# A change to a kernel

A Trainium2 kernel in raw Bass. Each change is traced through the code before it is run; then its result is given, and at the end why.

## The inputs

From the reference program:

~~~python
D_MODEL = 1024
BATCH = 1
SEQ = 1024
DEPTH = 1
D_MIX = D_MODEL
D_SSM = D_MIX // 2
SSM_GROUP = 16
N_SSM_GROUPS = D_SSM // SSM_GROUP
SSM_STATE = 64
N_DIR = 2
DT_MIN = 1e-3
DT_MAX = 1e-1
N_HEADS = 8
QK_NOPE_DIM = 64
QK_ROPE_DIM = 32
V_HEAD_DIM = 64
D_ATTN = N_HEADS * V_HEAD_DIM
Q_LORA_RANK = 256
KV_LORA_RANK = 128
ROPE_THETA = 10000.0
Q_BLOCK = 128
D_IN = D_SSM + Q_LORA_RANK + KV_LORA_RANK + QK_ROPE_DIM
N_EXPERTS = 64
TOP_K = 6
N_EXPERT_GROUPS = 8
TOPK_GROUPS = 4
D_EXPERT = 256
N_SHARED = 1
ROUTED_SCALE = 2.5
EXPERT_BLOCK = 128
DEEPNORM_ALPHA = (2 * DEPTH) ** 0.25
DEEPNORM_BETA = (8 * DEPTH) ** -0.25
LN_EPS = 1e-5
RMS_EPS = 1e-6
kernel_name = "hybrid_s5_mla_moe_deepnorm_encoder"
~~~

The reference program's inputs, by name, type and shape:

~~~text
x: float32 [1, 1024, 1024]
w_in: float32 [1, 1024, 928]
lam_re: float32 [1, 2, 32, 64]
lam_im: float32 [1, 2, 32, 64]
log_dt: float32 [1, 2, 32]
b_re: float32 [1, 2, 32, 64, 16]
b_im: float32 [1, 2, 32, 64, 16]
c_re: float32 [1, 2, 32, 16, 64]
c_im: float32 [1, 2, 32, 16, 64]
d_skip: float32 [1, 512]
w_glu: float32 [1, 512, 512]
b_glu: float32 [1, 512]
q_norm_g: float32 [1, 256]
w_uq: float32 [1, 256, 768]
kv_norm_g: float32 [1, 128]
w_ukv: float32 [1, 128, 1024]
w_o: float32 [1, 1024, 1024]
ln1_g: float32 [1, 1024]
ln1_b: float32 [1, 1024]
w_router: float32 [1, 1024, 64]
router_bias: float32 [1, 64]
we_gate: float32 [1, 64, 1024, 256]
we_up: float32 [1, 64, 1024, 256]
we_down: float32 [1, 64, 256, 1024]
ws_gate: float32 [1, 1024, 256]
ws_up: float32 [1, 1024, 256]
ws_down: float32 [1, 256, 1024]
ln2_g: float32 [1, 1024]
ln2_b: float32 [1, 1024]
~~~

## The kernel

This version passes the check below. Parts that the changes do not touch are left out, as marked.

~~~python
import math
from contextlib import ExitStack
import concourse.bass as bass
from concourse import mybir
f32 = mybir.dt.float32
i32 = mybir.dt.int32
u32 = mybir.dt.uint32
ALU = mybir.AluOpType
ACT = mybir.ActivationFunctionType
AX = mybir.AxisListType
P = 128
D = 1024
SEQ = 1024
T = 8
# ... lines 15 to 18 left out
CH = 16
N = 64
Q_RANK = 256
KV_RANK = 128
HEADS = 8
NOPE = 64
ROPE = 32
DQ = NOPE + ROPE
# ... lines 27 to 52 left out
    def sb(name, shape, dt):
        return ctx.enter_context(nc.sbuf_tensor(f"{stage}_{name}", shape, dt, side=side))
    def ps(name, shape):
        return ctx.enter_context(nc.psum_tensor(f"{stage}_{name}", shape, f32))
    def sem(name):
        held.append(nc.alloc_semaphore(name=f"{stage}_{name}"))
        return held[-1]
# ... lines 60 to 68 left out
        self.w_in, self.lam_re, self.lam_im, self.log_dt = [given[n] for n in ("w_in", "lam_re", "lam_im", "log_dt")]
        self.b_re, self.b_im, self.c_re, self.c_im = [given[n] for n in ("b_re", "b_im", "c_re", "c_im")]
        self.d_skip, self.w_glu, self.b_glu, self.q_norm_g = [given[n] for n in ("d_skip", "w_glu", "b_glu", "q_norm_g")]
        self.w_uq, self.kv_norm_g, self.w_ukv, self.w_o = [given[n] for n in ("w_uq", "kv_norm_g", "w_ukv", "w_o")]
# ... lines 73 to 75 left out
        self.consts, self.out = [given[n] for n in ("consts", "out")]
class Chain:
    def __init__(self, eng, sem, base=0):
        self.eng, self.sem, self.base, self.n = eng, sem, base, 0
    def link(self, ins):
        self.n += 1
        ins.then_inc(self.sem, 1)
        self.eng.wait_ge(self.sem, self.base + self.n)
C_ID, C_TRI, C_ONE, C_CHUNK, C_CHUNKR, C_COS, C_SIN, C_E, C_E128, C_TOK, C_PART, C_SGN, C_QUAD, C_END = [
    0, 128, 256, 384, 512, 640, 768, 896, 960, 1024, 1032, 1033, 1036, 1037]
def constants():
    import numpy as np
    c = np.zeros((P, C_END), np.float32)
    p = np.arange(P)
    c[:, C_ID:C_ID + P] = np.eye(P)
# ... lines 91 to 94 left out
    inv = (np.float32(10000.0) ** (-np.arange(0, ROPE, 2, dtype=np.float32) / np.float32(ROPE))).astype(np.float32)
    pos = (T * p[:, None] + np.arange(T)[None, :]).astype(np.float32)
    ang = (pos[:, :, None] * inv[None, None, :]).astype(np.float32).astype(np.float64)
    c[:, C_COS:C_COS + P] = np.cos(ang).reshape(P, P)
    c[:, C_SIN:C_SIN + P] = np.sin(ang).reshape(P, P)
    c[:, C_E:C_E + N_EXPERTS] = np.arange(N_EXPERTS)[None, :]
    c[:, C_E128:C_E128 + N_EXPERTS] = P * np.arange(N_EXPERTS)[None, :]
    c[:, C_TOK:C_TOK + T] = p[:, None] + P * np.arange(T)[None, :]
    c[:, C_PART] = p
    c[:, C_QUAD] = p // QD
# ... lines 105 to 111 stand in the diff
    k.const = const
    k.ident = const[:, C_ID:C_ID + P]
    k.tri = const[:, C_TRI:C_TRI + P]
    k.ones = const[:, C_ONE:C_ONE + P]
    k.iota_e = const[:, C_E:C_E + N_EXPERTS]
    k.iota_e128 = const[:, C_E128:C_E128 + N_EXPERTS]
    k.tok = const[:, C_TOK:C_TOK + T]
    k.cos = const[:, C_COS:C_COS + P].rearrange("p (t f) -> p t f", t=T)
    k.sin = const[:, C_SIN:C_SIN + P].rearrange("p (t f) -> p t f", t=T)
    k.chunk = const[:, C_CHUNK:C_CHUNK + NC]
    k.chunkr = const[:, C_CHUNKR:C_CHUNKR + NC]
    k.sgn = const[:, C_SGN:C_SGN + 1]
    k.sgn2pi = const[:, C_SGN + 1:C_SGN + 2]
    k.half_pi = const[:, C_SGN + 2:C_SGN + 3]
    k.part = const[:, C_PART:C_PART + 1]
    k.quad = const[:, C_QUAD:C_QUAD + 1]
# ... lines 128 to 138 left out
    k.u_d = nc.dram_tensor("u_d", (D_SSM, SEQ), f32).ap()
    k.ys_d = nc.dram_tensor("ys_d", (D_SSM, SEQ), f32).ap()
    k.expert_d = nc.dram_tensor("expert_d", (P,), i32).ap()
def phases(nc, dve, k, ch, b, u, d, turns, rounded):
# ... lines 143 to 146 left out
    nc.vector.tensor_tensor(fr, fr, rounded, ALU.subtract).then_inc(k.ph_done, 1)
# ... lines 148 to 151 left out
def turn_phases(nc, act, k, b, u):
    act.wait_ge(k.abs_done, b + 1)
# ... lines 154 to 160 stand in the diff
    C1, C2 = 6.28125, TWO_PI - 6.28125
    PI = 3.1415925
    NCV = Q_RANK + KV_RANK + ROPE
    with ExitStack() as ctx:
        sb, ps, sem = makers(nc, ctx, "proj", k.held)
# ... lines 166 to 172 stand in the diff
        rms = sb("rms", [P, 2, T], f32)
        gq = sb("gq", [P, 2], f32)
        gkv = sb("gkv", [P, 1], f32)
        p_x = ps("p_x", [P, 2, KD, P])
# ... lines 177 to 183 stand in the diff
        c_done, c_read, sq_done, ms_done, rms_done = sem("c_done"), sem("c_read"), sem("sq_done"), sem("ms_done"), sem("rms_done")
        u_done, u_read, scaled, c_turned, cT_read, own = sem("u_done"), sem("u_read"), sem("scaled"), sem("c_turned"), sem("cT_read"), sem("own")
        lr = sb("lr", [DG, P], f32)
        li = sb("li", [DG, P], f32)
        dt = sb("dt", [DG, 2], f32)
        mag = sb("mag", [DG, P], f32)
        th = sb("th", [DG, P], f32)
        turns = sb("turns", [DG, P], f32)
        tmp = sb("tmp", [DG, 2, P], f32)
        cs = sb("cs", [DG, 2, P], f32)
# ... lines 194 to 201 stand in the diff
        pt = spare[:, 0:4 * DG * 4].rearrange("p (i g m) -> p i g m", i=4, g=DG)
        rot = spare[:, 0:4 * T * (ROPE // 2)].rearrange("p (i t f) -> p i t f", i=4, t=T)
        p_p = p_x[:, 0, 0:4, :].rearrange("p k t -> p (k t)")
        lam_in, b_in, cm_in = sem("lam_in"), sem("b_in"), sem("cm_in")
        dt_done, lr_done, mag_done, ang_done, cs_done, par_done = sem("dt_done"), sem("lr_done"), sem("mag_done"), sem("ang_done"), sem("cs_done"), sem("par_done")
        par_turned, prm_kept, cm_turned = sem("par_turned"), sem("prm_kept"), sem("cm_turned")
        k.ph_done, k.abs_done, k.tab_done = sem("ph_done"), sem("abs_done"), sem("tab_done")
# ... lines 209 to 215 stand in the diff
                sp.dma_start(k.x[:, t, :], xv[:, t, :]).then_inc(x_in[t], 16)
                if t == 0:
                    sp.dma_start(w[:, :, D_SSM:], wv[:, :, D_SSM:]).then_inc(w_in, 16)
            sp.dma_start(w[:, :, 0:D_SSM], wv[:, :, 0:D_SSM]).then_inc(wu_in, 16)
            for kk in range(2):
                sp.dma_start(gq[:, kk:kk + 1], k.q_norm_g[0, kk * P:(kk + 1) * P].rearrange("(p o) -> p o", o=1)).then_inc(g_in, 16)
            sp.dma_start(gkv[:, :], k.kv_norm_g[0].rearrange("(p o) -> p o", o=1)).then_inc(g_in, 16)
            for half in range(2):
                cols = slice(half * N, (half + 1) * N)
                sp.dma_start(lr[:, cols], k.lam_re[0].rearrange("d g n -> (d g) n")).then_inc(lam_in, 16)
                sp.dma_start(li[:, cols], k.lam_im[0].rearrange("d g n -> (d g) n")).then_inc(lam_in, 16)
            sp.dma_start(dt[:, 0:1], k.log_dt[0].rearrange("d (g o) -> (d g) o", o=1)).then_inc(lam_in, 16)
            for half in range(2):
                rows, other = slice(half * N, (half + 1) * N), slice((1 - half) * N, (2 - half) * N)
                src = (k.b_re, k.b_im)[half][0].rearrange("d g n p -> n (d g) p")
                sp.dma_start(b1[rows, :, :], src).then_inc(b_in, 16)
                sp.dma_start(b2[other, :, :], src).then_inc(b_in, 16)
            for i, src in enumerate((k.c_re, k.c_im, k.c_re)):
# ... lines 234 to 239 stand in the diff
                sp.dma_start(k.u_d[m * P:(m + 1) * P, :], uT[:, m, :]).then_inc(k.u_out, 16)
        @block.tensor
        def _(pe):
            def turn_x(t):
# ... lines 244 to 247 left out
                for half in range(2):
                    for q in range(4):
                        kk = half * 4 + q
                        last = nc.tensor.transpose(p_x[:, t % 2, kk, :], k.x[:, t, kk::KD], k.ident)
                    last.then_inc(x_turned, 1)
            def turn_c(t):
                pe.wait_ge(scaled, t + 1)
                if t >= 2:
                    pe.wait_ge(cT_read, t - 1)
# ... lines 257 to 263 stand in the diff
                if t + 1 < T:
                    turn_x(t + 1)
                pe.wait_ge(xT_dve, t + 1)
                pe.wait_ge(xT_act, t + 1)
                if t == 0:
                    pe.wait_ge(w_in, 16)
                if t >= 2:
                    pe.wait_ge(c_read, t - 1)
                for kk in range(KD):
                    last = nc.tensor.matmul(p_c[:, t % 2, 0:NCV], xT[:, kk, t * P:(t + 1) * P], w[:, kk, D_SSM:],
                                            start=(kk == 0), stop=(kk == KD - 1))
# ... lines 275 to 302 left out
        def _(act):
            for t in range(T):
                act.wait_ge(x_turned, 2 * t + 2)
                nc.scalar.activation(xT[:, 4:8, t * P:(t + 1) * P], p_x[:, t % 2, 4:8, :], ACT.Copy).then_inc(xT_act, 1)
            act.wait_ge(lam_in, 80)
            nc.scalar.activation(dt[:, 1:2], dt[:, 0:1], ACT.Exp).then_inc(dt_done, 1)
            for t in range(T):
                act.wait_ge(c_read, t + 1)
# ... lines 311 to 318 left out
            nc.scalar.activation(mag[:, :], lr[:, :], ACT.Exp, scale=dt[:, 1:2]).then_inc(mag_done, 1)
# ... lines 320 to 323 left out
            for n in range(8):
                m, half = n // 2, n % 2
                act.wait_ge(u_done, n + 1)
                nc.scalar.activation(uT[:, m, half * 512:(half + 1) * 512], p_u[:, n % 2, :], ACT.Copy).then_inc(u_read, 1)
# ... lines 328 to 332 left out
        def _(dve):
            ch = Chain(dve, own)
# ... lines 335 to 341 stand in the diff
                if t:
                    keep_c(t - 1)
# ... lines 344 to 360 left out
            c1, c2 = c[:, :, NCV - 32:NCV - 16], c[:, :, NCV - 16:NCV]
            dve.wait_ge(c_read, T)
            nc.vector.tensor_tensor(rot[:, 0], c1, k.cos, ALU.mult)
            nc.vector.tensor_tensor(rot[:, 1], c2, k.sin, ALU.mult)
            nc.vector.tensor_tensor(rot[:, 2], c1, k.sin, ALU.mult)
# ... lines 366 to 371 stand in the diff
                nc.vector.tensor_scalar(c[:, t, 0:Q_RANK], c[:, t, 0:Q_RANK], rms[:, 0, t:t + 1], None, ALU.mult)
                nc.vector.tensor_scalar(c[:, t, Q_RANK:Q_RANK + KV_RANK], c[:, t, Q_RANK:Q_RANK + KV_RANK],
# ... lines 374 to 416 left out
            for m in (1, 2, 4):
# ... lines 418 to 424 left out
                tt(k.pw[:, 0, :, 1 + m:1 + 2 * m], pt[:, 0, :, 0:m], pt[:, 1, :, 0:m], ALU.subtract)
# ... lines 426 to 429 left out
            cr = p_x[:, 0].rearrange("p a (g c) -> p (a g) c", c=CH)
            ci = p_x[:, 1].rearrange("p a (g c) -> p (a g) c", c=CH)
            nc.vector.tensor_copy(k.c1[:, :, :], cr)
            nc.vector.tensor_copy(k.c2[:, :, :], ci)
# ... lines 434 to 436 left out
            for t in range(T):
                cols = slice(t * P, (t + 1) * P)
                dve.wait_ge(c_turned, t + 1)
                nc.vector.tensor_scalar(k.cqT[:, 0, cols], p_c[:, t % 2, 0:P], gq[:, 0:1], None, ALU.mult)
# ... lines 441 to 447 stand in the diff
                    for d in range(2):
# ... lines 449 to 452 left out
def gelu_sigmoid(nc, k, m):
    return nc.scalar.activation(k.glu_a[m], k.glu_a[m], ACT.Sigmoid, scale=GELU * CUBE)
def gelu_product(nc, k, m):
    return nc.vector.tensor_tensor(k.glu_s[m], k.glu_s[m], k.glu_a[m], ALU.mult)
def attend_and_scan(nc, k, block):
    SCALE = DQ ** -0.5
    GB = 4
    NG = 2 * GB
    S = T + 1
# ... lines 462 to 469 stand in the diff
        rtotal = sb("rtotal", [P, 2], f32)
        pr = sb("pr", [P, SEQ], f32)
        prT = sb("prT", [P, T, P], f32)
        U = k.ring_a[:, :].rearrange("p (g n) -> p g n", g=G)
        ta = sb("ta", [P, GB, S, CH], f32)
        tb = sb("tb", [P, GB, S, CH], f32)
        vs = sb("vs", [P, NG, T, CH], f32)
        bs = sb("bs", [P, NG, CH], f32)
        ed1 = sb("ed1", [P, NG, S, CH], f32)
        ed2 = sb("ed2", [P, NG, T, CH], f32)
        vsT = sb("vsT", [P, NG, 3 * N], f32)
        ysb = sb("ysb", [P, GB, NC], f32)
        ka = sb("ka", [CH, GB, 2 * T - 1, CH], f32)
        kd = sb("kd", [CH, GB, CH], f32)
        kt = sb("kt", [P, GB, T * CH], f32)
# ... lines 485 to 487 left out
        gc = sb("gc", [P, NG, NC + 1], f32)
# ... lines 489 to 495 stand in the diff
        p_p = ps("p_p", [P, 512])
        p_v = ps("p_v", [P, 2, GB, NC])
# ... lines 498 to 504 stand in the diff
        vs_done, vs_turned, vsT_kept, ed_done = sem("vs_done"), sem("vs_turned"), sem("vsT_kept"), sem("ed_done")
        k_done, k_kept, ka_done = sem("k_done"), sem("k_kept"), sem("ka_done")
# ... lines 507 to 517 stand in the diff
        @block.sync
        def _(sp):
            def batch(b):
                sp.wait_ge(ka_done, b + 1)
                for j in range(T):
                    sp.dma_start(kt[j * CH:(j + 1) * CH, :, :],
                                 ka[:, :, T - 1 - j:2 * T - 1 - j, :].rearrange("c g l d -> c g (l d)")).then_inc(kt_in, 16)
                sp.wait_ge(y_kept, b + 1)
                for j in range(T):
                    sp.dma_start(yv[j][:, bass.ds(b * GB, GB), :], ysb[j * CH:(j + 1) * CH, :, :]).then_inc(y_out, 16)
            sp.sem_inc(y_out, 1)
            uv = k.u_d.rearrange("(g c) (j n) -> j c g n", c=CH, j=T)
            yv = k.ys_d.rearrange("(g c) (j n) -> j c g n", c=CH, j=T)
            sp.wait_ge(k.u_out, 16 * 4)
            sp.wait_ge(k.u_read, 8)
            sp.wait_ge(k.c_turned, T)
            sp.wait_ge(k.cT_read, T)
            for first, end in ((0, 2 * GB), (2 * GB, G)):
                for j in range(T):
                    sp.dma_start(U[j * CH:(j + 1) * CH, first:end, :], uv[j][:, first:end, :]).then_inc(u_in, 16)
            with sp.Fori(0, HEADS // 2 - 1) as hh:
                for u in range(2):
                    h = hh * 2 + u
                    sp.wait_ge(part_done, h * NP + NP)
# ... lines 542 to 561 left out
            sp.wait_ge(skip_in, 16 * 8)
        @block.tensor
# ... lines 564 to 570 stand in the diff
                last.then_inc(scored, 1)
# ... lines 572 to 594 stand in the diff
                for r in range(GB):
                    last = nc.tensor.transpose(quarters[:, r, :], vs[:, d * GB + r].rearrange("p j c -> p (j c)"), k.ident)
                last.then_inc(vs_turned, 1)
            def kernels(b, d):
                pe.wait_ge(ed_done, b * 2 + 2 - d)
                for r in range(GB):
                    last = nc.tensor.matmul(quarters[0:CH, r, :], bs[:, d * GB + r, :],
                                            ed1[:, d * GB + r, d:d + T, :].rearrange("p j c -> p (j c)"), start=True, stop=True)
                last.then_inc(k_done, 1)
            def effects(b, d):
                pe.wait_ge(vsT_kept, b * 2 + d + 1)
# ... lines 606 to 624 left out
            def head(hh, u, following):
                h = hh * 2 + u
                kept = h * NP + NP
                for t in range(T):
# ... lines 629 to 632 left out
                    elif following:
                        scores(h + 1, 1 - u, 0)
                    if t == 3:
                        if following:
                            pe.wait_ge(part_kept, kept + 3)
# ... lines 638 to 640 left out
                    for half in range(2):
                        for r in range(4):
                            j = half * 4 + r
                            last = nc.tensor.transpose(p_t[:, j, :], pr[:, j * P:(j + 1) * P], k.ident)
# ... lines 645 to 659 stand in the diff
                    if t == 1:
                        effects(h, 1)
                    if t == 7 and following:
                        effects(h + 1, 0)
                    pe.wait_ge(pT_kept, n * 2 + 2)
                    if t == 0:
                        pe.wait_ge(part_kept, kept)
# ... lines 667 to 670 left out
                    if t == 0:
                        if following:
                            pe.wait_ge(part_kept, kept + 1)
# ... lines 674 to 691 stand in the diff
            pe.wait_ge(part_kept, NP)
            scores(0, 0, 0)
            pe.wait_ge(vsT_kept, 1)
            turn_vs(0, 1)
            pe.wait_ge(u_in, 16 * T * 2)
            effects(0, 0)
            pe.wait_ge(vsT_kept, 2)
            kernels(0, 1)
            with pe.Fori(0, HEADS // 2 - 1) as hh:
                for u in range(2):
                    head(hh, u, True)
            head(HEADS // 2 - 1, 0, True)
            head(HEADS // 2 - 1, 1, False)
        @block.scalar
        def _(act):
# ... lines 707 to 721 stand in the diff
                                     accum_out=total[:, t % 4:t % 4 + 1]).then_inc(probs, 1)
            def keep_vsT(b, d):
                own_rows = slice(d * GB, (d + 1) * GB)
                act.wait_ge(vs_turned, b * 2 + d + 1)
                nc.scalar.activation(vsT[:, own_rows, 0:P], quarters, ACT.Copy)
                nc.scalar.activation(vsT[:, own_rows, P:3 * N], quarters[:, :, 0:N], ACT.Copy).then_inc(vsT_kept, 1)
            def keep_kernels(b, d):
                got = quarters[0:CH].rearrange("c g (l d) -> c g l d", d=CH)
                act.wait_ge(k_done, b * 2 + 2 - d)
                if d:
                    nc.scalar.activation(ka[:, :, 0:T, :], got, ACT.Copy).then_inc(k_kept, 1)
                else:
                    nc.scalar.activation(kd[:, :, :], got[:, :, 0, :], ACT.Copy)
                    nc.scalar.activation(ka[:, :, T:, :], got[:, :, 1:, :], ACT.Copy).then_inc(k_kept, 1)
            def keep_outputs(b):
                act.wait_ge(y_out, b * 16 * T + 1)
                act.wait_ge(y_done, b + 1)
                nc.scalar.activation(ysb[:, :, :], quarters, ACT.Copy).then_inc(y_kept, 1)
            def head(hh, u, following, more):
                h = hh * 2 + u
                for t in range(T):
# ... lines 743 to 748 left out
                    for half in range(2):
                        act.wait_ge(p_turned, 2 * n + half + 1)
                        nc.scalar.activation(prT[:, 4 * half:4 * half + 4, :], p_t[:, 4 * half:4 * half + 4, :], ACT.Copy).then_inc(pT_kept, 1)
# ... lines 752 to 768 left out
            act.wait_ge(k.c_turned, T)
            act.wait_ge(k.cT_read, T)
            for j, i in enumerate(FIRST_ORDER):
                keep_part(0, 0, i, j + 1, banks[j % 2])
# ... lines 773 to 776 left out
            with act.Fori(0, HEADS // 2 - 1) as hh:
                for u in range(2):
                    head(hh, u, True, True)
            head(HEADS // 2 - 1, 0, True, False)
            head(HEADS // 2 - 1, 1, False, False)
            act.wait_ge(cubed, 1)
            gelu_sigmoid(nc, k, 0)
# ... lines 784 to 799 stand in the diff
            def finish(ch, h, t):
                dve.wait_ge(o_done, h * T + (t + 1))
                ch.link(nc.vector.reciprocal(rtotal[:, t % 2:t % 2 + 1], total[:, t % 4:t % 4 + 1]))
                nc.vector.tensor_scalar(k.o[:, t, bass.ds(h * DV, DV)], p_o[:, 0:DV],
                                        rtotal[:, t % 2:t % 2 + 1], None, ALU.mult).then_inc(o_read, 1)
            def combine(ch, out, pr, pi, x, y, op, n):
                w = [P, GB, n, CH]
# ... lines 807 to 809 left out
            def of(b, d):
                return bass.ds(b * GB + d * G, GB)
            def inputs(ch, b, d):
                dg = of(b, d)
                pw = k.pb[:, :, dg, 1:S] if d == 0 else k.pw[:, :, dg, 0:T]
                combine(ch, vs[:, d * GB:(d + 1) * GB], pw[:, 0], pw[:, 1], k.b1[:, dg, :], k.b2[:, dg, :], ALU.add, T).then_inc(vs_done, 1)
                dve.wait_ge(vs_done, b * 2 + d + 1)
            def edge(ch, b, d):
# ... lines 818 to 820 left out
                combine(ch, ed1[:, d * GB:(d + 1) * GB], pw[:, 0], pw[:, 1], k.e1[:, dg, :], k.c2[:, dg, :], ALU.subtract, S).then_inc(ed_done, 1)
# ... lines 822 to 856 left out
            def cube(m):
                dve.wait_ge(squared, m + 1)
# ... lines 859 to 865 stand in the diff
                        top(h * T + (t + 1), (t + 1) % T)
                    if t == 0:
                        states(chs, h, u, 0)
                    if t == 1:
                        add_kernels(h)
# ... lines 871 to 878 stand in the diff
                    if following and t in (4, 5):
                        inputs(chs, h + 1, t - 4)
                    if following and t == 5:
                        other_edge(chs, h + 1, 1)
                    if following and t in (6, 7):
                        edge(chs, h + 1, 7 - t)
                    if not following and t in (4, 5, 6):
                        skipped(t - 4)
                    if not following and t in (5, 6, 7):
                        cube(t - 5)
                    if not following and t == 7:
                        skipped(3)
                    finish(ch, h, t)
                assert ch.n == LINKS or not following, ch.n
                assert chs.n == SECOND + (FIRST if following else 0) + (MORE if more else 0), chs.n
            dve.wait_ge(k.c_turned, T)
# ... lines 895 to 898 left out
            dve.sem_inc(o_read, 1)
            dve.wait_ge(k.u_out, 16 * 4)
# ... lines 901 to 908 stand in the diff
            other_edge(chs, 0, 1)
            assert chs.n == FIRST
            with dve.Fori(0, HEADS // 2 - 1) as hh:
                for u in range(2):
                    head(hh, u, True, True)
            head(HEADS // 2 - 1, 0, True, False)
            head(HEADS // 2 - 1, 1, False, False)
def shared_gate_up(nc, k, n, part, sums):
    half, f = n // KF, n % KF
    for kk in range(KD):
        last = nc.tensor.matmul(sums[:, part * 512:(part + 1) * 512], k.ws_gu[:, kk, part * F + f * P:part * F + (f + 1) * P],
                                k.x1T[:, kk, half * 512:(half + 1) * 512], start=(kk == 0), stop=(kk == KD - 1))
    return last
def load_gate_up(eng, k, slot, expert):
    one = bass.ds(expert, 1)
    for part, w in enumerate((k.we_gate, k.we_up)):
        eng.dma_start(k.moe_gu[slot][:, part, :], w[0].rearrange("e (p k) f -> e p (k f)", k=KD)[one].rearrange("e p w -> (e p) w")).then_inc(k.gu_in[slot], 16)
def load_down(eng, k, slot, expert):
    eng.dma_start(k.moe_dn[slot][:, :], k.we_down[0].rearrange("e (p k) n -> e p (k n)", k=KF)[bass.ds(expert, 1)].rearrange("e p w -> (e p) w")).then_inc(k.dn_in[slot], 16)
# ... lines 928 to 930 left out
def mix_norm_route(nc, k):
    with ExitStack() as ctx:
        sb, ps, sem = makers(nc, ctx, "mix", k.held)
# ... lines 934 to 937 left out
        b1 = sb("b1", [P, D], f32)
# ... lines 939 to 988 left out
        score_done, member_done, ranked, rank_read, own = sem("score_done"), sem("member_done"), sem("ranked"), sem("rank_read"), sem("own")
# ... lines 990 to 995 left out
        def _(sp):
            sp.dma_start(k.mix_w[:, :, :], k.w_o[0].rearrange("(k p) n -> p k n", p=P)).then_inc(k.mix_w_in, 16)
            sp.dma_start(g1[:, :], k.ln1_g.to_broadcast([P, D])).then_inc(ln_in, 16)
            sp.dma_start(b1[:, :], k.ln1_b.to_broadcast([P, D])).then_inc(ln_in, 16)
# ... lines 1000 to 1030 left out
        def _(pool):
# ... lines 1032 to 1042 left out
            nc.gpsimd.indirect_dma_start(entries[0:OVER, :, :].rearrange("b s o -> b (s o)"), None,
                                         k.slot_d.rearrange("(b s) o -> b (s o)", s=P),
                                         bass.IndirectOffsetOnAxis(ap=where_i[0:OVER, 1:2], axis=0)).then_inc(over_in, 16)
        @block.tensor
        def _(pe):
# ... lines 1048 to 1055 left out
            def mix(t):
# ... lines 1057 to 1063 left out
                for half in range(2):
                    cols = slice(half * 512, (half + 1) * 512)
                    for kk in range(4):
                        nc.tensor.matmul(p_m[:, t % 2, cols], oT[:, t % 2, kk, :], w_o[:, 4 + kk, cols], start=(kk == 0), stop=False)
                for half in range(2):
                    cols = slice(half * 512, (half + 1) * 512)
                    for kk in range(4):
                        if t == 0 and half == 0:
                            pe.wait_ge(sT_done, kk + 1)
# ... lines 1073 to 1075 left out
            def turn_x(t):
                pe.wait_ge(x1_done, t + 1)
                for half in range(2):
                    for q in range(4):
                        kk = half * 4 + q
# ... lines 1081 to 1098 left out
            def gate(m):
                if m >= 2:
                    pe.wait_ge(z_sig, m - 1)
                for kk in range(4):
                    if m == 0:
                        pe.wait_ge(s_done, kk + 1)
                    for half in range(2):
                        cols = slice(half * 512, (half + 1) * 512)
# ... lines 1107 to 1155 left out
        def _(act):
            def keep_oT(t):
                act.wait_ge(o_turned, t + 1)
                nc.scalar.activation(oT[:, t % 2, :, :].rearrange("p k t -> p (k t)"), p_o[:, :], ACT.Copy).then_inc(oT_done, 1)
# ... lines 1160 to 1184 left out
            for t in range(T):
                act.wait_ge(x_turned, 2 * t + 2)
                nc.scalar.activation(k.x1T[:, :, t * P:(t + 1) * P], p_x[:, :, :], ACT.Copy).then_inc(xT_act, 1)
# ... lines 1188 to 1198 left out
        def _(dve):
            ch = Chain(dve, own)
            def norm(t):
# ... lines 1202 to 1205 left out
                for half in range(2):
                    cols = slice(half * 512, (half + 1) * 512)
                    dve.wait_ge(mixed, 2 * t + half + 1)
                    nc.vector.scalar_tensor_tensor(r[:, cols], k.x[:, t, cols], ALPHA, p_m[:, t % 2, cols], ALU.mult, ALU.add).then_inc(mix_read, 1)
# ... lines 1210 to 1220 left out
                nc.vector.scalar_tensor_tensor(xt, r[:, :], rstd[:, 0:1], b1[:, :], ALU.mult, ALU.add).then_inc(x1_done, 1)
# ... lines 1222 to 1328 left out
def moe_experts(nc, k):
    E = N_EXPERTS
    with ExitStack() as ctx:
        sb, ps, sem = makers(nc, ctx, "moe", k.held)
# ... lines 1333 to 1342 left out
        b2 = sb("b2", [P, D], f32)
# ... lines 1344 to 1369 left out
        sum_out, ln_in, own = sem("sum_out"), sem("ln2_in"), sem("ln2_own")
# ... lines 1371 to 1375 left out
        def _(sp):
# ... lines 1377 to 1379 left out
            sp.dma_start(b2[:, :], k.ln2_b.to_broadcast([P, D])).then_inc(ln_in, 16)
# ... lines 1381 to 1416 left out
        def _(pool):
            def gather(n, col, u, c, free=None):
                if free is not None:
                    pool.wait_ge(x_turned, free)
                nc.gpsimd.tensor_copy(idx[:, c, :], k.block_idx[:, bass.ds(col, 1), :].rearrange("p b g -> p (b g)")).then_inc(idx_done, 1)
                pool.wait_ge(idx_done, n + 1)
                pool.sem_inc(idx_seen, 1)
                for g in range(NQ):
                    nc.gpsimd.indirect_dma_start(xg[:, u, g, :], None, x1_quarters,
                                                 bass.IndirectOffsetOnAxis(ap=idx[:, c, g:g + 1], axis=0),
                                                 bounds_check=NQ * SEQ - 1, oob_is_err=False).then_inc(xg_in[u], 16)
# ... lines 1428 to 1467 left out
        def _(pe):
# ... lines 1469 to 1499 left out
            for n in range(2 * T):
                t, cols = n // 2, slice(n % 2 * 512, (n % 2 + 1) * 512)
# ... lines 1502 to 1531 left out
        def _(act):
# ... lines 1533 to 1535 left out
            def keep_y(e, u, col, sent=True):
# ... lines 1537 to 1539 left out
                nc.scalar.activation(y[:, u, 0:512], p_y[:, 0:512], ACT.Copy, scale=k.block_w[:, bass.ds(col, 1)]).then_inc(y_act, 1)
# ... lines 1541 to 1573 left out
            for t in range(T):
# ... lines 1575 to 1577 left out
                nc.scalar.activation(junk[:, :], k.x[:, t, :], ACT.Copy, accum_out=tot[:, 0, t:t + 1]).then_inc(added, 1)
# ... lines 1579 to 1584 left out
        def _(dve):
# ... lines 1586 to 1600 left out
            def keep_y(e, u, col, sent=True):
# ... lines 1602 to 1604 left out
                nc.vector.tensor_scalar(y[:, u, 512:D], p_y[:, 512:D], k.block_w[:, bass.ds(col, 1)], None, ALU.mult).then_inc(y_dve, 1)
            for n in range(2 * T):
                t, cols = n // 2, slice(n % 2 * 512, (n % 2 + 1) * 512)
                dve.wait_ge(s_done, n + 1)
                nc.vector.scalar_tensor_tensor(k.x[:, t, cols], k.x[:, t, cols], ALPHA, p_s[:, n % 2, :], ALU.mult, ALU.add).then_inc(s_read, 1)
# ... lines 1610 to 1662 left out
            def finish(t):
                dve.wait_ge(std_done, t + 1)
                ch.link(nc.vector.reciprocal(rstd[:, t:t + 1], std[:, t:t + 1]))
                nc.vector.scalar_tensor_tensor(k.x[:, t, :], k.x[:, t, :], rstd[:, t:t + 1], b2[:, :], ALU.mult, ALU.add).then_inc(out_done, 1)
# ... lines 1667 to 1681 left out
def build(nc, k):
    with ExitStack() as ctx:
# ... lines 1684 to 1686 left out
        with ExitStack() as mixers:
            with ExitStack() as states:
                sb, _, _ = makers(nc, states, "states", side="right")
                k.b1, k.b2, k.c1, k.c2, k.e1, k.f2 = [sb(n, [P, 2 * G, CH], f32) for n in ("b1", "b2", "c1", "c2", "e1", "f2")]
# ... lines 1691 to 1693 left out
                k.m8 = sb("m8", [P, 2 * G], f32)
                with ExitStack() as latents:
# ... lines 1696 to 1703 stand in the diff
                    block = latents.enter_context(nc.Block())
                    project(nc, k, block)
# ... lines 1706 to 1715 left out
            k.s_hT = sb("hT", [P, KF, SEQ], f32)
# ... lines 1717 to 1730 left out
def kernel(**inputs):
# ... lines 1732 to 1736 left out
    for name in _INS:
        a = _np.ascontiguousarray(inputs[name])
        arrays[f"in_{name}_dram"] = a
        aps[name] = nc.dram_tensor(f"in_{name}_dram", a.shape, mybir.dt.from_np(a.dtype), kind="ExternalInput").ap()
    c = constants()
    arrays["in_consts_dram"] = c
    aps["consts"] = nc.dram_tensor("in_consts_dram", c.shape, f32, kind="ExternalInput").ap()
    aps["out"] = nc.dram_tensor("out_0_dram", (1, SEQ, D), f32, kind="ExternalOutput").ap()
# ... lines 1745 to 1747 left out
~~~

## The check

Each version is built for the chip and then run in the instruction-level simulator with its race detector on. The run must end, and the outputs must be finite and agree with the reference within bounds. A version can fail by a data race, a semaphore race, a deadlock, NaN or inf, wrong values, a read of memory that it has not written, or a refusal by the build. The simulator fills memory that was never written with NaN and refuses most reads of bytes that still belong to an earlier tile.

## Change 1, to the kernel above

~~~diff
--- before.py
+++ after.py
@@ -105,7 +105,11 @@
     c[:, C_SGN] = np.where(p < N, 1.0, -1.0)
     c[:, C_SGN + 2] = math.pi / 2
     c[:, C_SGN + 1] = np.float32(6.2831850) * c[:, C_SGN]
-    return c
+    turned = ang.transpose(2, 1, 0).reshape(ROPE // 2, SEQ)
+    rope = np.zeros((P, SEQ), np.float32)
+    rope[NOPE:DQ] = np.tile(np.cos(turned), (2, 1))
+    rope[DQ:P] = np.concatenate([-np.sin(turned), np.sin(turned)])
+    return np.concatenate([c, rope], axis=1)
 def persistent(nc, ctx, k):
     sb, _, _ = makers(nc, ctx, "all")
     const = sb("const", [P, C_END], f32)
@@ -154,7 +158,10 @@
     nc.scalar.activation(k.sin_t[u], k.sin_t[u], ACT.Sin, scale=k.sgn2pi)
     nc.scalar.activation(k.cos_t[u], k.cos_t[u], ACT.Sin, scale=-6.2831850, bias=k.half_pi).then_inc(k.tab_done, 1)
 def load_heads(eng, k, h, u):
-    eng.dma_start(k.wq[:, u], k.w_uq[0].rearrange("(k p) n -> p k n", p=P)[:, :, bass.ds(h * DQ, DQ)]).then_inc(k.head_in[u], 16)
+    wq = k.w_uq[0].rearrange("(k p) n -> p k n", p=P)
+    eng.dma_start(k.wq[:, u, :, 0:DQ], wq[:, :, bass.ds(h * DQ, DQ)]).then_inc(k.head_in[u], 16)
+    eng.dma_start(k.wq[:, u, :, DQ:DQ + 16], wq[:, :, bass.ds(h * DQ + (NOPE + 16), 16)]).then_inc(k.head_in[u], 16)
+    eng.dma_start(k.wq[:, u, :, DQ + 16:P], wq[:, :, bass.ds(h * DQ + NOPE, 16)]).then_inc(k.head_in[u], 16)
     eng.dma_start(k.wkv[:, u, :], k.w_ukv[0][:, bass.ds(h * (NOPE + DV), NOPE + DV)]).then_inc(k.head_in[u], 16)
 def project(nc, k, block):
     DG = 2 * G
@@ -166,7 +173,7 @@
         w = sb("w", [P, KD, D_SSM + NCV], f32)
         xT = sb("xT", [P, KD, SEQ], f32)
         uT = k.o[:, :, :].rearrange("p t n -> p (t n)").rearrange("p (m s) -> p m s", m=4)
-        c = sb("c", [P, T, NCV], f32)
+        c = sb("c", [P, T, NCV + ROPE], f32)
         sq = sb("sq", [P, Q_RANK], f32)
         ssq = sb("ssq", [P, 2, T], f32)
         ms = sb("ms", [P, 2, T], f32)
@@ -177,7 +184,7 @@
         p_c = ps("p_c", [P, 2, 512])
         p_u = ps("p_u", [P, 2, 512])
         const_in, w_in, wu_in, g_in = sem("const_in"), sem("w_in"), sem("wu_in"), sem("g_in")
-        k.u_out = sem("u_out")
+        k.u_out, k.rope_in = sem("u_out"), sem("rope_in")
         k.head_in = [sem(f"head_in{u}") for u in range(2)]
         x_in = [sem(f"x_in{t}") for t in range(T)]
         x_turned, xT_dve, xT_act = sem("x_turned"), sem("xT_dve"), sem("xT_act")
@@ -194,8 +201,7 @@
         par = sb("par", [DG, 6, P], f32)
         ar, ai, kr, ki, t8, m8 = [par[:, i, :] for i in range(6)]
         prm = sb("prm", [P, 6, DG], f32)
-        b1 = sb("b1", [P, DG, CH], f32)
-        b2 = sb("b2", [P, DG, CH], f32)
+        b1, b2 = k.c1, k.c2
         c_rows = sb("c_rows", [P, 8, 3 * N], f32)
         ba, bb = k.e1, k.f2
         spare = k.pb[:, :, :, :].rearrange("p i g s -> p (i g s)")
@@ -209,7 +215,7 @@
         k.u_read, k.c_turned, k.cT_read = u_read, c_turned, cT_read
         @block.sync
         def _(sp):
-            sp.dma_start(k.const[:, :], k.consts).then_inc(const_in, 16)
+            sp.dma_start(k.const[:, :], k.consts[:, 0:C_END]).then_inc(const_in, 16)
             xv = k.x_in[0].rearrange("(c j) d -> c j d", j=T)
             wv = k.w_in[0].rearrange("(p k) n -> p k n", k=KD)
             for t in range(T):
@@ -234,6 +240,7 @@
                 sp.dma_start(c_rows[:, :, i * N:(i + 1) * N],
                              src[0].rearrange("d g p n -> (d g p) n").rearrange("(a r) n -> r a n", r=P)).then_inc(cm_in, 16)
             load_heads(sp, k, 0, 0)
+            sp.dma_start(k.rope[NOPE:P, :], k.consts[NOPE:P, C_END:C_END + SEQ]).then_inc(k.rope_in, 16)
             load_heads(sp, k, 1, 1)
             for m in range(4):
                 sp.wait_ge(u_read, 2 * m + 2)
@@ -257,7 +264,7 @@
                 nc.tensor.transpose(p_c[:, t % 2, 0:P], c[:, t, 0:P], k.ident)
                 nc.tensor.transpose(p_c[:, t % 2, P:2 * P], c[:, t, P:2 * P], k.ident)
                 nc.tensor.transpose(p_c[:, t % 2, 2 * P:3 * P], c[:, t, 2 * P:3 * P], k.ident)
-                nc.tensor.transpose(p_c[0:DQ, t % 2, 3 * P:4 * P], c[:, t, NCV - DQ:NCV], k.ident).then_inc(c_turned, 1)
+                nc.tensor.transpose(p_c[:, t % 2, 3 * P:4 * P], c[:, t, NCV - DQ:NCV + ROPE], k.ident).then_inc(c_turned, 1)
             pe.wait_ge(const_in, 16)
             turn_x(0)
             for t in range(T):
@@ -335,7 +342,7 @@
             tt, ts_, stt = nc.vector.tensor_tensor, nc.vector.tensor_scalar, nc.vector.scalar_tensor_tensor
             def keep_c(t):
                 dve.wait_ge(c_done, t + 1)
-                nc.vector.tensor_copy(c[:, t, :], p_c[:, t % 2, 0:NCV]).then_inc(c_read, 1)
+                nc.vector.tensor_copy(c[:, t, 0:NCV], p_c[:, t % 2, 0:NCV]).then_inc(c_read, 1)
             for t in range(T):
                 dve.wait_ge(x_turned, 2 * t + 1)
                 nc.vector.tensor_copy(xT[:, 0:4, t * P:(t + 1) * P], p_x[:, t % 2, 0:4, :]).then_inc(xT_dve, 1)
@@ -366,6 +373,7 @@
             ch.link(nc.vector.tensor_tensor(rot[:, 3], c2, k.cos, ALU.mult))
             nc.vector.tensor_tensor(c1, rot[:, 0], rot[:, 1], ALU.subtract)
             ch.link(nc.vector.tensor_tensor(c2, rot[:, 2], rot[:, 3], ALU.add))
+            ch.link(nc.vector.tensor_copy(c[:, :, NCV:NCV + ROPE], c[:, :, NCV - ROPE:NCV]))
             dve.wait_ge(rms_done, 1)
             ch.link(nc.vector.reciprocal(rms[:, :, :], rms[:, :, :]))
             for t in range(T):
@@ -441,7 +449,7 @@
                 nc.vector.tensor_scalar(k.cqT[:, 1, cols], p_c[:, t % 2, P:2 * P], gq[:, 1:2], None, ALU.mult)
                 nc.vector.tensor_scalar(k.ckvT[:, cols], p_c[:, t % 2, 2 * P:3 * P], gkv[:, 0:1], None, ALU.mult)
                 for u in range(2):
-                    last = nc.vector.tensor_copy(k.kT[NOPE:DQ, u, cols], p_c[NOPE:DQ, t % 2, 3 * P:4 * P])
+                    last = nc.vector.tensor_copy(k.kT[NOPE:P, u, cols], p_c[NOPE:P, t % 2, 3 * P:4 * P])
                 last.then_inc(cT_read, 1)
                 if t in (3, 5):
                     b = (t - 3) // 2
@@ -462,8 +470,7 @@
     with ExitStack() as ctx:
         sb, ps, sem = makers(nc, ctx, "att", k.held)
         wq, wkv, w_in = k.wq, k.wkv, k.head_in
-        q = sb("q", [P, T, DQ], f32)
-        qT = sb("qT", [DQ, 2, SEQ], f32)
+        qT = sb("qT", [P, 2, SEQ], f32)
         v = sb("v", [P, 2, T, DV], f32)
         nmax = sb("nmax", [P, 2], f32)
         total = sb("total", [P, 4], f32)
@@ -489,7 +496,6 @@
         gsn = sb("gsn", [P, NG, NC + 1], f32)
         flat = [x[:, :, :, :].rearrange("p g s c -> p (g s c)") for x in (ta, tb)]
         ra, rb = [x[:, 0:GB * NC].rearrange("p (g n) -> p g n", g=GB) for x in flat]
-        rot = flat[0][:, 0:4 * T * (ROPE // 2)].rearrange("p (i t f) -> p i t f", i=4, t=T)
         p_s = ps("p_s", [P, SEQ])
         p_t = ps("p_t", [P, T, P])
         p_o = ps("p_o", [P, 512])
@@ -498,7 +504,7 @@
         banks = [p_t[:, 4 * half:4 * half + 4, :].rearrange("p k t -> p (k t)") for half in range(2)]
         quarters = p_p[:, :].rearrange("p (r n) -> p r n", r=GB)
         kT = k.kT
-        part_done, part_kept, q_rotated = sem("part_done"), sem("part_kept"), sem("q_rotated")
+        part_done, part_kept, q_nope = sem("part_done"), sem("part_kept"), sem("q_nope")
         scored, topped, probs, p_turned, pT_kept = sem("scored"), sem("topped"), sem("probs"), sem("p_turned"), sem("pT_kept")
         o_done, o_read, own = sem("o_done"), sem("o_read"), sem("own")
         u_in, y_out, kt_in = sem("u_in"), sem("y_out"), sem("kt_in")
@@ -507,11 +513,10 @@
         v_done, v_read, g_done, y_done, y_kept, own_s = sem("v_done"), sem("v_read"), sem("g_done"), sem("y_done"), sem("y_kept"), sem("own_s")
         skip_done, cubed, squared, s_sig, yu_in = sem("skip_done"), sem("cubed"), sem("squared"), sem("s_sig"), [sem(f"yu_in{m}") for m in range(4)]
         w_glu_in, skip_in = sem("w_glu_in"), sem("skip_in")
-        PARTS = ("q", "q", "k", "k", "qT", "qT", "v")
+        PARTS = ("q", "q", "k", "k", "v")
         NP = len(PARTS)
-        ROTATE = 3
-        FIRST_ORDER = (0, 2, 1, 3, 6, 4, 5)
-        LINKS = T + 1
+        FIRST_ORDER = (0, 2, 1, 3, 4)
+        LINKS = T
         FIRST = 2 * 1 + 2 * 1 + 2
         SECOND = 2 * 3 + 2
         MORE = 2 * 2
@@ -564,7 +569,7 @@
         def _(pe):
             def scores(h, u, t):
                 if t == 0:
-                    pe.wait_ge(part_kept, h * NP + 6)
+                    pe.wait_ge(part_kept, h * NP + NP)
                 for half in range(2):
                     last = nc.tensor.matmul(p_s[:, half * 512:(half + 1) * 512], qT[:, u, t * P:(t + 1) * P],
                                             kT[:, u, half * 512:(half + 1) * 512], start=True, stop=True)
@@ -572,23 +577,16 @@
             def part(h, u, i, p_p=p_p):
                 what, second = PARTS[i], PARTS[:i].count(PARTS[i])
                 if what == "q":
-                    for r in range(4):
-                        t = second * 4 + r
-                        for kk in range(2):
-                            last = nc.tensor.matmul(p_p[:, r * DQ:(r + 1) * DQ], k.cqT[:, kk, t * P:(t + 1) * P],
-                                                    wq[:, u, kk, :], start=(kk == 0), stop=(kk == 1))
+                    for kk in range(2):
+                        last = nc.tensor.matmul(p_p[:, :], wq[:, u, kk, :], k.cqT[:, kk, second * 512:(second + 1) * 512],
+                                                start=(kk == 0), stop=(kk == 1))
                 elif what == "k":
                     last = nc.tensor.matmul(p_p[0:NOPE, :], wkv[:, u, 0:NOPE], k.ckvT[:, second * 512:(second + 1) * 512],
                                             start=True, stop=True)
-                elif what == "v":
+                else:
                     for t in range(T):
                         last = nc.tensor.matmul(p_p[:, t * DV:(t + 1) * DV], k.ckvT[:, t * P:(t + 1) * P], wkv[:, u, NOPE:],
                                                 start=True, stop=True)
-                else:
-                    if second == 0:
-                        pe.wait_ge(q_rotated, h + 1)
-                    for r in range(4):
-                        last = nc.tensor.transpose(p_p[0:DQ, r * P:(r + 1) * P], q[:, second * 4 + r, :], k.ident)
                 last.then_inc(part_done, 1)
             def turn_vs(b, d):
                 pe.wait_ge(vs_done, b * 2 + d + 1)
@@ -645,15 +643,13 @@
                         last.then_inc(p_turned, 1)
                     if following and t < NP:
                         if t == 0:
-                            pe.wait_ge(w_in[1 - u], (hh + u) * 32 + 32)
+                            pe.wait_ge(w_in[1 - u], (hh + u) * 64 + 64)
                             pe.wait_ge(part_kept, kept)
                             pe.wait_ge(k_kept, h * 2 + 1)
                         elif t == 1:
                             pe.wait_ge(k_kept, h * 2 + 2)
                         elif t == 3:
                             pe.wait_ge(y_kept, h + 1)
-                        elif t == 6:
-                            pe.wait_ge(vsT_kept, h * 2 + 3)
                         else:
                             pe.wait_ge(part_kept, kept + t)
                         part(h + 1, 1 - u, t)
@@ -674,18 +670,21 @@
                         else:
                             pe.wait_ge(k_kept, h * 2 + 1)
                         kernels(h, 0)
-                    if following and t in (5, 6):
-                        pe.wait_ge(part_kept, kept + t + 1)
-                        turn_vs(h + 1, t - 5)
+                    if following and t == 5:
+                        pe.wait_ge(part_kept, kept + NP)
+                        turn_vs(h + 1, 0)
+                    if following and t == 6:
+                        pe.wait_ge(vsT_kept, h * 2 + 3)
+                        turn_vs(h + 1, 1)
                     if following and t == 7:
                         pe.wait_ge(vsT_kept, h * 2 + 4)
                         kernels(h + 1, 1)
-            pe.wait_ge(w_in[0], 32)
+            pe.wait_ge(w_in[0], 64)
             pe.wait_ge(k.u_read, 8)
             for j, i in enumerate(FIRST_ORDER):
                 pe.wait_ge(k.cT_read, 4 if j < 2 else T)
                 if j >= 2:
-                    pe.wait_ge(part_kept, j - 1)
+                    pe.wait_ge(part_kept, j // 2 * 2)
                 part(0, 0, i, banks[j % 2])
             pe.wait_ge(k.cT_read, T)
             turn_vs(0, 0)
@@ -707,15 +706,13 @@
             def keep_part(h, u, i, nth=None, p_p=p_p):
                 what, second = PARTS[i], PARTS[:i].count(PARTS[i])
                 act.wait_ge(part_done, h * NP + (i + 1) if nth is None else nth)
+                cols = slice(second * 512, (second + 1) * 512)
                 if what == "q":
-                    last = nc.scalar.activation(q[:, 4 * second:4 * second + 4, :].rearrange("p t n -> p (t n)"), p_p[:, 0:4 * DQ], ACT.Copy)
+                    nc.scalar.activation(qT[0:NOPE, u, cols], p_p[0:NOPE, :], ACT.Copy, scale=SCALE).then_inc(q_nope, 1)
                 elif what == "k":
-                    last = nc.scalar.activation(kT[0:NOPE, u, second * 512:(second + 1) * 512], p_p[0:NOPE, :], ACT.Copy)
-                elif what == "v":
-                    last = nc.scalar.activation(v[:, u].rearrange("p t n -> p (t n)"), p_p[:, :], ACT.Copy)
+                    nc.scalar.activation(kT[0:NOPE, u, cols], p_p[0:NOPE, :], ACT.Copy).then_inc(part_kept, 1)
                 else:
-                    last = nc.scalar.activation(qT[:, u, second * 512:(second + 1) * 512], p_p[0:DQ, :], ACT.Copy, scale=SCALE)
-                last.then_inc(part_kept, 1)
+                    nc.scalar.activation(v[:, u].rearrange("p t n -> p (t n)"), p_p[:, :], ACT.Copy).then_inc(part_kept, 1)
             def exponent(n, t):
                 act.wait_ge(topped, n + 1)
                 nc.scalar.activation(pr[:, :], p_s[:, :], ACT.Exp, bias=nmax[:, t % 2:t % 2 + 1],
@@ -784,16 +781,11 @@
         @block.vector
         def _(dve):
             tt = nc.vector.tensor_tensor
-            def rotate(ch, h, kept=None):
-                dve.wait_ge(part_kept, h * NP + 2 if kept is None else kept)
-                q1, q2 = q[:, :, NOPE:NOPE + 16], q[:, :, NOPE + 16:DQ]
-                tt(rot[:, 0], q1, k.cos, ALU.mult)
-                tt(rot[:, 1], q2, k.sin, ALU.mult)
-                tt(rot[:, 2], q1, k.sin, ALU.mult)
-                ch.link(tt(rot[:, 3], q2, k.cos, ALU.mult))
-                tt(q1, rot[:, 0], rot[:, 1], ALU.subtract)
-                tt(q2, rot[:, 2], rot[:, 3], ALU.add).then_inc(q_rotated, 1)
-                dve.wait_ge(q_rotated, h + 1)
+            def keep_rope(h, u, second, p_p=p_p):
+                cols = slice(second * 512, (second + 1) * 512)
+                dve.wait_ge(q_nope, h * 2 + second + 1)
+                nc.vector.scalar_tensor_tensor(qT[NOPE:P, u, cols], p_p[NOPE:P, :], SCALE, k.rope[NOPE:P, cols],
+                                               ALU.mult, ALU.mult).then_inc(part_kept, 1)
             def top(n, t):
                 dve.wait_ge(scored, n + 1)
                 nc.vector.tensor_reduce(nmax[:, t % 2:t % 2 + 1], p_s[:, :], AX.X, ALU.max, negate=True).then_inc(topped, 1)
@@ -859,7 +851,7 @@
                 gelu_cube(nc, k, m).then_inc(cubed, 1)
             def head(hh, u, following, more):
                 h = hh * 2 + u
-                ch = Chain(dve, own, h * LINKS + 1)
+                ch = Chain(dve, own, h * LINKS)
                 chs = Chain(dve, own_s, h * (FIRST + SECOND + MORE) - (0 if more or following else MORE) + FIRST)
                 for t in range(T):
                     if following or t + 1 < T:
@@ -871,8 +863,8 @@
                         other_edge(chs, h, 0)
                     if t == 2:
                         states(chs, h, u, 1)
-                    if following and t == ROTATE:
-                        rotate(ch, h + 1)
+                    if following and t < 2:
+                        keep_rope(h + 1, 1 - u, t)
                     if more and t in (3, 4):
                         d = t - 3
                         phases(nc, dve, k, chs, h + 2, u, d, k.t8[:, of(h + 2, d)], ra)
@@ -901,8 +893,10 @@
             dve.sem_inc(v_read, 1)
             chs = Chain(dve, own_s)
             inputs(chs, 0, 0)
+            dve.wait_ge(k.rope_in, 16)
+            keep_rope(0, 0, 0, banks[0])
             inputs(chs, 0, 1)
-            rotate(Chain(dve, own), 0, 3)
+            keep_rope(0, 0, 1, banks[0])
             edge(chs, 0, 1)
             top(0, 0)
             edge(chs, 0, 0)
@@ -1696,8 +1690,9 @@
                     sb, _, _ = makers(nc, latents, "latents", side="right")
                     k.cqT = sb("cqT", [P, 2, SEQ], f32)
                     k.ckvT = sb("ckvT", [P, SEQ], f32)
-                    k.kT = sb("kT", [DQ, 2, SEQ], f32)
-                    k.wq = sb("wq", [P, 2, 2, DQ], f32)
+                    k.kT = sb("kT", [P, 2, SEQ], f32)
+                    k.rope = sb("rope", [P, SEQ], f32)
+                    k.wq = sb("wq", [P, 2, 2, P], f32)
                     k.wkv = sb("wkv", [P, 2, NOPE + DV], f32)
                     mixer_tile, _, _ = makers(nc, mixers, "mixers")
                     k.o = mixer_tile("o", [P, T, 512], f32)
~~~

### Trace

1. Hunks in diff order.
- `constants`: appends a [128, 1024] `rope` block, rows 64..127.
- `load_heads`: `wq` filled by three DMAs plus `wkv`, four increments of `head_in[u]`.
- `project` tiles: `c` grows to 448 columns; new semaphore `rope_in`; `b1, b2` become `k.c1, k.c2`.
- sync queue: const load sliced; `k.rope[NOPE:P]` loaded.
- `turn_c`, `keep_c`, rotation: fourth transpose is 128 wide; rope columns copied to 416..447; `kT` rows 64..127 written.
- `attend_and_scan` tiles: `q`, `rot` removed; `qT` has 128 rows; `q_rotated` becomes `q_nope`; NP = 5, LINKS = 8.
- PE: q parts produce transposed q directly; waits renumbered.
- ACT: `keep_part` writes rows 0..63 of `qT`. DVE: `keep_rope` writes rows 64..127, called at t = 0, 1 and in the prologue.
- `latents`: `kT` 128 rows, new `rope`, wider `wq`.

2. Is the algebra right? `wq` columns 64..79 are q1, 80..95 q2, 96..111 q2 (source offset 80), 112..127 q1 (offset 64). `rope` rows 64..95 are cos twice, 96..111 are -sin, 112..127 are sin. `kT` rows 64..95 are rotated k1', k2', and rows 96..127 the same again. The sum is k1'(q1 cos - q2 sin) + k2'(q2 cos + q1 sin), which is the old rotated product. SCALE is applied by ACT on rows 0..63 and by `keep_rope` on the rest.

3. Is the column order right? Tokens load as `(c j) d -> c j d`, so column t*128 + p is token 8p + t. `ang` is (p, t, f); `transpose(2, 1, 0)` gives (f, t, p), reshaped to column t*128 + p. It agrees. `c` and `rope` are both float32 with 128 rows, so the concatenation holds, and `k.consts[:, 0:C_END]` matches `const`.

4. Who writes the new columns of `c`? `c[:, :, NCV:NCV + ROPE]` is copied after `ch.link` on the c2 add and is itself linked. The scaling loop follows, and PE waits `scaled` before the transpose. The slice NCV-DQ..NCV+ROPE is 320..447, 128 columns, rope at rows 64..95 and the copy at 96..127. All 128 rows of that PSUM slice are written before DVE copies rows 64..127. The start partition is 64 on both operands.

5. Does using `k.c1`, `k.c2` for raw b destroy anything? Both are [128, 64, 16], as the old tiles were, and belong to `states`, opened before `project`. They are overwritten by `nc.vector.tensor_copy(k.c1[:, :, :], cr)`. The reads of b1 and b2 are left out, so their position relative to that copy stays open. The printed aliases `ba, bb = k.e1, k.f2` are further scratch in final state tiles, so this arrangement already exists beside it; that does not prove the order.

6. Space. Project: c +1024, rope +4096, wq +2*2*32*4 = 512, b1 and b2 -8192: net -2560 bytes. Attend: q -3072, rope +4096, wq +512: net +1536 bytes. `kT` and `qT` keep their bytes, since allocation covers all partitions. The attend total cannot be formed from the printed lines. Its printed tiles come to about 61 KB, while w, xT and c alone in project are 29696 + 32768 + 14336 = 76800 bytes, before `c_rows`, `par` and the rest. The larger stage shrinks on the printed figures.

7. `head_in` counts. Four DMAs give 64. Head 0 waits `w_in[0], 64`. In the loop, hh = 0, u = 0 needs slot 1 at 64; u = 1 needs slot 0 at 128, its second load; hh = 2, u = 1 needs (2+1)*64+64 = 256, the fourth load, head 6. The last following head has hh = 3, u = 0: 256 on slot 1. All agree. Reloading follows `part_done >= h*NP+NP`, after that head's last read of the slot.

8. Prologue parts: order q0, k0, q1, k1, v on banks 0, 1, 0, 1, 0. Both `keep_rope` calls name `banks[0]`, correct. Can `part_kept`, now incremented by ACT and DVE, let PE through early? Before j = 2 only q0 (DVE) and k0 (ACT) can increment; PE waits 2, so both are required. j = 3 waits 2 again. Before j = 4 it waits 4, and only q1 and k1 exist beyond 2. Scores wait 5. No partial value that either engine could supply is used.

9. Prologue progress. DVE runs `inputs(chs, 0, 0)`, waits `rope_in`, and waits `q_nope` 1. ACT gives it after `part_done` 1. DVE increments, PE issues q1, ACT makes `q_nope` 2 while DVE does `inputs(chs, 0, 1)`, then the second call. Neither `inputs` waits on PE. The rope DMA precedes only an SP wait on `u_read`, so it is issued without depending on attend. No cycle.

10. Loop, h = 0, kept = 5. At t = 0 PE issues q0 of head 1, then o; `part_kept` 6 is awaited before `kernels(h, 0)` reuses `p_p`. At t = 1 `k_kept` 2 frees the bank and q1 goes out. At t = 2 PE waits 7, part k0. At t = 3 it waits 8 before the outputs and `y_kept` before k1. At t = 4 it waits 9 for v; at t = 5 it waits 10 before `turn_vs`. At t = 6 `vsT_kept` 3 and at t = 7 `vsT_kept` 4 match `keep_vsT(1, 0)` and `(1, 1)`. Inside the loop one increment is outstanding at a time. The ACT calls in `head` are left out; the visible PE test is `t < NP`.

11. Can DVE hold the wait for 6 for ever? DVE at t = 0 does `top` for t = 1 (scores issued earlier by PE), `states(chs, h, u, 0)` (effects issued at t = 7 of the head before, or the prologue), then `keep_rope`, and only then `finish`. At t = 1 `add_kernels` needs `kernels(h, 0)`, released by the t = 0 `keep_rope`, which is already past. The body of `states` is left out, but its printed PE input predates this head. Middle h = 3 and the last following h = 6 repeat the order: kept = 20 and 35, `q_nope` waits 9, 10 and 15, 16.

12. Is `qT[:, 1-u]` free at t = 0, earlier than before? Its last readers are the scores of head h-1, issued at t = 6 of that head. The Trainium skill's TensorE page says matmuls start and complete in program order, so `part_done` of the new q0 covers them. ACT waits on it and DVE waits on ACT's `q_nope`.

13. PSUM and operand rules for `keep_rope`. The Trainium skill's PSUM page makes two engines on one bank and quadrant a collision and allows VectorE one PSUM tensor input. ACT reads partitions 0..63 and DVE 64..127, and `dve.wait_ge(q_nope, ...)` orders them anyway. The inputs are one PSUM and one SBUF operand, all at partition 64. PE rewrites only after `part_kept`. The q matmul outputs 128 x 512 fp32, one bank.

14. Attend tiles lie over project tiles and now begin lower. The first writers wait: ACT on `k.c_turned` and `k.cT_read` at T, DVE on `k.c_turned` T. PE reads of w, xT and c precede the last `c_turned`. This covers the new placement of `qT` in particular.

15. Removed pieces. `rotate` held one `own` link per head plus one in the prologue; LINKS = T and base h*LINKS fit `finish` alone: head 1 starts at 8. `flat` stays for `ra`, `rb`; `rot` in attend has no printed user left. `chs` counts do not change, since `keep_rope` links nothing.

16. Weighing. No fault follows from the printed lines. The riskiest new access is the DVE read of `p_p[NOPE:P]` beside PE's reuse of the bank; it closes with `pe.wait_ge(part_kept, kept + 1)` for q0 and `pe.wait_ge(part_kept, kept + t)` at t = 2 for q1 in the loop and `j // 2 * 2` in the prologue. What remains open is the unseen order of b reads against the `k.c1` copy, and the attend total. The forecast is a pass.

Verdict before the run: it passes the check (chance of passing: 84 in 100).

### Result

The version passed the check.

## Why change 1 passed

A near version failed with a data race:

~~~text
PsumBankConflict: PSUM bank conflict (core 0): DVE READ(att_p_t) and the earlier PE WRITE(att_p_t) both use PSUM bank 2, partitions 64-95, and nothing orders them: the earlier instruction is PE instruction #251 and engine DVE is only synchronized with PE instructions through #248.
Prior Instruction I-1015 :  PE Matmult out=[dt.float32@att_p_t_set:[[1024, 128], [1, 512]]] in=[dt.float32@latents_cqT_set+1536:[[2048, 128], [1, 512]], dt.float32@latents_wq_set+128:[[512, 128], [1, 128]]] start_tensor_calc=False stop_tensor_calc=True tile_size=(128, 128) tile_position=(0, 0)  update:S[att_part_done]++1
[cut]
~~~

From that version to this one:

~~~diff
--- before.py
+++ after.py
@@ -685,5 +685,5 @@
                 pe.wait_ge(k.cT_read, 4 if j < 2 else T)
                 if j >= 2:
-                    pe.wait_ge(part_kept, j - 1)
+                    pe.wait_ge(part_kept, j // 2 * 2)
                 part(0, 0, i, banks[j % 2])
             pe.wait_ge(k.cT_read, T)
~~~

Q parts are now evacuated by two engines. ACT copies rows 0 to 63 and raises `q_nope`; DVE's `keep_rope` then reads `p_p[NOPE:P, :]` and raises `part_kept`. K parts raise `part_kept` from ACT alone, so in the prologue a count of 1 can come from k0 while DVE still has to read q0 in `banks[0]`.

The near version waited `j - 1`, which is 1 at j = 2, and PE could issue q1 into `banks[0]`. The message shows this: DVE READ against a PE Matmult in bank 2, partitions 64-95, whose operand `latents_cqT_set+1536` is q1's second matmul (1024 + 512). DVE was synchronized only through PE #248, while the write is #251.

`j // 2 * 2` gives 2, 2 and 4 for j = 2, 3, 4. Only q0 and k0 can supply the first 2, and q1 and k1 the next 2, so each bank is fully read before reuse. In the kernel before the change `j - 1` sufficed because ACT alone kept every part, in order.

The deciding rule is in the code: a count fed by two engines identifies a part only when no increment that it leaves out can come before one that it counts. The Trainium skill's PSUM page gives the hazard: two engines on one bank and quadrant.

On a chip. No chip run of this version is shown, and a pass in the simulator leaves that open.

The trace in hindsight. The forecast was right. Step 8 decided it: "only q0 (DVE) and k0 (ACT) can increment; PE waits 2, so both are required". It closes the place where the near version raced, and step 16 names that access as the riskiest. The recounted values hold: 64 to 256 for `head_in`, 76800 bytes, -2560 and +1536, waits 6 to 10, `q_nope` 9, 10, 15 and 16. Steps 5 and 6 left open the order of the b reads against the `k.c1` copy and the attend total; the pass settles both for the check. Steps 10 and 11 leaned on left-out ACT calls and the body of `states`. Step 14's overlap of attend with project tiles is an inference from the pools.

To carry over. When one of several results starts being read out by a second engine that increments the same semaphore, recheck each wait that counted results in order: before the bank is rewritten, it must leave out no increment that can come before one that it counts.
